# A change to a kernel

A Trainium2 kernel in Tile for eight cores. Each change is traced through the code before it is run; then its result is given, and at the end why.

## The reference

~~~python
import math
import jax, jax.numpy as jnp
from jax import lax
import numpy as np
D_MODEL = 1024
BATCH = 1
SEQ = 1024
DEPTH = 1
CHUNK = 64
Q_BLOCK = 128
SPARSE_Q_BLOCK = 64
D_MIX = D_MODEL
A_HEADS = 4
A_QK_DIM = 64
A_V_DIM = 2 * A_QK_DIM
A_WIDTH = A_HEADS * A_V_DIM
A_QK_WIDTH = A_HEADS * 2 * A_QK_DIM
B_HEADS = 8
B_HEAD_DIM = 64
B_WIDTH = B_HEADS * B_HEAD_DIM
IDX_HEADS = 4
IDX_DIM = 64
TOPK_MAX = 256
N_BUCKETS = 32
MAX_DISTANCE = 128
N_BIAS_HEADS = A_HEADS + B_HEADS
EPS = 1e-6
SPLIT_SIZES = (A_QK_WIDTH, A_QK_WIDTH, A_WIDTH, A_WIDTH,
               B_WIDTH, B_WIDTH, B_WIDTH, B_WIDTH,
               IDX_HEADS * IDX_DIM, IDX_DIM, IDX_HEADS)
D_IN_PROJ = sum(SPLIT_SIZES)
kernel_name = "hybrid_diffattn_dsa_streaming_block"
def rmsnorm(x, w):
    xf = x.astype(jnp.float32)
    y = xf * lax.rsqrt(jnp.mean(xf * xf, axis=-1, keepdims=True) + EPS)
    return (y * w.astype(jnp.float32)).astype(x.dtype)
def t5_bucket(rel):
    nb = N_BUCKETS // 2
    ret = jnp.where(rel > 0, nb, 0)
    n = jnp.abs(rel)
    max_exact = nb // 2
    nf = jnp.maximum(n, 1).astype(jnp.float32)
    large = max_exact + (jnp.log(nf / max_exact) / math.log(MAX_DISTANCE / max_exact)
                         * (nb - max_exact)).astype(jnp.int32)
    large = jnp.minimum(large, nb - 1)
    return ret + jnp.where(n < max_exact, n, large)
def diff_attention(q1, q2, k1, k2, v, lam, bias_table):
    B, S, H, dv = v.shape
    pos = jnp.arange(S, dtype=jnp.int32)
    scale = A_QK_DIM ** -0.5
    def block(i):
        start = i * Q_BLOCK
        qb1 = lax.dynamic_slice_in_dim(q1, start, Q_BLOCK, axis=1)
        qb2 = lax.dynamic_slice_in_dim(q2, start, Q_BLOCK, axis=1)
        qpos = start + jnp.arange(Q_BLOCK, dtype=jnp.int32)
        rel = pos[None, :] - qpos[:, None]
        bias = jnp.transpose(bias_table[t5_bucket(rel)], (2, 0, 1)).astype(jnp.float32)
        allowed = (pos[None, :] // CHUNK) <= (qpos[:, None] // CHUNK)
        def probs(qb, k):
            s = jnp.einsum('bqhd,bkhd->bhqk', qb, k).astype(jnp.float32) * scale + bias
            s = jnp.where(allowed, s, -jnp.inf)
            return jax.nn.softmax(s, axis=-1)
        p = probs(qb1, k1) - lam * probs(qb2, k2)
        return jnp.einsum('bhqk,bkhd->bqhd', p.astype(v.dtype), v)
    out = lax.map(block, jnp.arange(S // Q_BLOCK))
    return jnp.transpose(out, (1, 0, 2, 3, 4)).reshape(B, S, H, dv)
def dsa_attention(q, k, v, iq, ik, iw, bias_table, k_sel):
    B, S, H, D = v.shape
    pos = jnp.arange(S, dtype=jnp.int32)
    scale = D ** -0.5
    idx_scale = (IDX_HEADS ** -0.5) * (IDX_DIM ** -0.5)
    gather = jax.vmap(lambda kk, ss: kk[ss])
    def block(i):
        start = i * SPARSE_Q_BLOCK
        qb = lax.dynamic_slice_in_dim(q, start, SPARSE_Q_BLOCK, axis=1)
        iqb = lax.dynamic_slice_in_dim(iq, start, SPARSE_Q_BLOCK, axis=1)
        iwb = lax.dynamic_slice_in_dim(iw, start, SPARSE_Q_BLOCK, axis=1)
        qpos = start + jnp.arange(SPARSE_Q_BLOCK, dtype=jnp.int32)
        allowed = (pos[None, :] // CHUNK) <= (qpos[:, None] // CHUNK)
        idx_logits = jnp.einsum('bqhd,bkd->bqhk', iqb, ik).astype(jnp.float32)
        score = jnp.einsum('bqh,bqhk->bqk', iwb.astype(jnp.float32) * idx_scale,
                           jax.nn.relu(idx_logits))
        score = jnp.where(allowed[None], score, -jnp.inf)
        _, sel = lax.top_k(score, k_sel)
        valid = (sel // CHUNK) <= (qpos[None, :, None] // CHUNK)
        kg = gather(k, sel)
        vg = gather(v, sel)
        s = jnp.einsum('bqhd,bqkhd->bhqk', qb, kg).astype(jnp.float32) * scale
        rel = sel - qpos[None, :, None]
        bias = jnp.transpose(bias_table[t5_bucket(rel)], (0, 3, 1, 2)).astype(jnp.float32)
        s = jnp.where(valid[:, None], s + bias, -jnp.inf)
        p = jax.nn.softmax(s, axis=-1)
        return jnp.einsum('bhqk,bqkhd->bqhd', p.astype(v.dtype), vg)
    out = lax.map(block, jnp.arange(S // SPARSE_Q_BLOCK))
    return jnp.transpose(out, (1, 0, 2, 3, 4)).reshape(B, S, H, D)
def hybrid_layer(x, norm_w, w_in, w_out, lq1, lk1, lq2, lk2, subln_w, rel_bias, layer_idx):
    B, S, _ = x.shape
    h = rmsnorm(x, norm_w)
    proj = jnp.einsum('bsd,de->bse', h, w_in)
    split_at = np.cumsum(SPLIT_SIZES)[:-1].tolist()
    aq, ak, av, ag, bq, bk, bv, bg, iq, ik, iw = jnp.split(proj, split_at, axis=-1)
    aq = aq.reshape(B, S, A_HEADS, 2, A_QK_DIM)
    ak = ak.reshape(B, S, A_HEADS, 2, A_QK_DIM)
    av = av.reshape(B, S, A_HEADS, A_V_DIM)
    lambda_init = 0.8 - 0.6 * math.exp(-0.3 * layer_idx)
    lam = (jnp.exp(jnp.sum(lq1.astype(jnp.float32) * lk1.astype(jnp.float32)))
           - jnp.exp(jnp.sum(lq2.astype(jnp.float32) * lk2.astype(jnp.float32)))
           + lambda_init)
    ao = diff_attention(aq[..., 0, :], aq[..., 1, :], ak[..., 0, :], ak[..., 1, :], av,
                        lam, rel_bias[:, :A_HEADS])
    ao = rmsnorm(ao, subln_w) * (1.0 - lambda_init)
    ao = ao.reshape(B, S, A_WIDTH) * jax.nn.silu(ag)
    k_sel = min(TOPK_MAX, S // 4)
    bo = dsa_attention(bq.reshape(B, S, B_HEADS, B_HEAD_DIM),
                       bk.reshape(B, S, B_HEADS, B_HEAD_DIM),
                       bv.reshape(B, S, B_HEADS, B_HEAD_DIM),
                       iq.reshape(B, S, IDX_HEADS, IDX_DIM), ik, iw,
                       rel_bias[:, A_HEADS:], k_sel)
    bo = bo.reshape(B, S, B_WIDTH) * jax.nn.silu(bg)
    y = jnp.einsum('bse,ed->bsd', jnp.concatenate([ao, bo], axis=-1), w_out)
    return x + y
def setup_float32(seed: int = 0) -> dict:
    key = jax.random.key(0)
    ks = jax.random.split(key, 12)
    f32 = jnp.float32
    x = jax.random.normal(ks[0], (BATCH, SEQ, D_MODEL), f32)
    norm_w = 1.0 + 0.01 * jax.random.normal(ks[1], (DEPTH, D_MODEL), f32)
    w_in = jax.random.normal(ks[2], (DEPTH, D_MODEL, D_IN_PROJ), f32) * D_MODEL ** -0.5
    w_out = jax.random.normal(ks[3], (DEPTH, D_MIX, D_MODEL), f32) * D_MIX ** -0.5
    lambda_q1 = 0.1 * jax.random.normal(ks[4], (DEPTH, A_QK_DIM), f32)
    lambda_k1 = 0.1 * jax.random.normal(ks[5], (DEPTH, A_QK_DIM), f32)
    lambda_q2 = 0.1 * jax.random.normal(ks[6], (DEPTH, A_QK_DIM), f32)
    lambda_k2 = 0.1 * jax.random.normal(ks[7], (DEPTH, A_QK_DIM), f32)
    subln_w = 1.0 + 0.01 * jax.random.normal(ks[8], (DEPTH, A_V_DIM), f32)
    rel_bias = 0.5 * jax.random.normal(ks[9], (N_BUCKETS, N_BIAS_HEADS), f32)
    final_norm_w = 1.0 + 0.01 * jax.random.normal(ks[10], (D_MODEL,), f32)
    return {"x": x, "norm_w": norm_w, "w_in": w_in, "w_out": w_out,
            "lambda_q1": lambda_q1, "lambda_k1": lambda_k1,
            "lambda_q2": lambda_q2, "lambda_k2": lambda_k2,
            "subln_w": subln_w, "rel_bias": rel_bias, "final_norm_w": final_norm_w}
def reference_float32(x, norm_w, w_in, w_out, lambda_q1, lambda_k1, lambda_q2, lambda_k2,
              subln_w, rel_bias, final_norm_w):
    for l in range(DEPTH):
        x = hybrid_layer(x, norm_w[l], w_in[l], w_out[l], lambda_q1[l], lambda_k1[l],
                         lambda_q2[l], lambda_k2[l], subln_w[l], rel_bias, l)
    return rmsnorm(x, final_norm_w)
_drawn_inputs = setup_float32
def setup_float32(seed=0):
    import zlib
    import numpy as np
    out = dict(_drawn_inputs(seed))
    spreads = {}
    factors = {'norm_w': 6.452,
     'lambda_k1': 5.597,
     'lambda_q2': 5.953,
     'subln_w': 8.0,
     'final_norm_w': 5.843}
    for name, (base, spread) in spreads.items():
        noise = np.random.default_rng([zlib.crc32(name.encode()), seed]).standard_normal(out[name].shape)
        drawn = base * np.exp(spread * noise) if base else spread * noise
        out[name] = __import__('jax').numpy.asarray(drawn.astype(out[name].dtype))
    for name, factor in factors.items():
        out[name] = (out[name] * factor).astype(out[name].dtype)
    return out
def setup_inputs():
    return {k: jnp.asarray(v).astype(jnp.bfloat16) for k, v in setup_float32(0).items()}
def reference(**inputs):
    out = reference_float32(**{k: v.astype(jnp.float32) for k, v in inputs.items()})
    return jax.tree.map(lambda v: v.astype(jnp.bfloat16), out)
~~~

## The kernel

This version passes the check below. Lines that stand in the diff are not repeated here, as marked.

~~~python
from contextlib import ExitStack
import numpy as np
import ml_dtypes
import concourse.bass as bass
from concourse import mybir
from concourse.libnrt import PhysicalAddress
from concourse.replica_groups import get_dma_mask_from_physical, logical_to_physical_core_id
F32 = mybir.dt.float32
F16 = mybir.dt.float16
BF = mybir.dt.bfloat16
ACT = mybir.ActivationFunctionType
ALU = mybir.AluOpType
AX = mybir.AxisListType
GROUPS = [list(range(8))]
BUCKET_STEPS = [(-90, 14), (-63, 13), (-45, 12), (-31, 11), (-22, 10), (-15, 9), (-11, 8), (-7, 7), (-6, 6),
                (-5, 5), (-4, 4), (-3, 3), (-2, 2), (-1, 1), (0, 0), (1, 17), (2, 18), (3, 19), (4, 20), (5, 21),
# ... lines 17 to 25 stand in the diff
    return {}
def _bucket_onehot():
    rel = np.arange(-255, 129)
    b = np.full(rel.shape, 15)
    for start, v in BUCKET_STEPS:
        b[rel >= start] = v
    e = np.zeros((32, rel.size), np.float32)
# ... lines 33 to 52 stand in the diff
    V, S, G, T, D = nc.vector, nc.scalar, nc.gpsimd, nc.tensor, nc.sync
    x, w_in, w_out = ins["x"], ins["w_in"], ins["w_out"]
    out = outs[0]
    eye = np.eye(128, dtype=np.float32)
    c_idh = nc.inline_tensor(np.concatenate([eye, eye[::-1]], 1).astype(np.float16), "c_idh")
    c_oneh = nc.inline_tensor(_bucket_onehot(), "c_oneh")
    c_row = nc.inline_tensor(_row_table(), "c_row")
    c_iota = nc.inline_tensor(np.broadcast_to(np.arange(1024, dtype=np.float16), (128, 1024)).copy(), "c_iota")
    bias_dram = nc.dram_tensor("bias_scratch", [12, 384], F16)
    pid_s = nc.sync.partition_id()
    pid_t = nc.tensor.partition_id()
    wv = w_in[0].rearrange("(k p) e -> p k e", p=128)
    with tc.sbuf_pool(name="per", bufs=1) as per, tc.sbuf_pool(name="wk", bufs=2) as wk, \
            tc.sbuf_pool(name="sm", bufs=4) as sm:
        early = ExitStack()
        ps = early.enter_context(tc.psum_pool(name="ps", bufs=2))
        pt = early.enter_context(tc.psum_pool(name="pt", bufs=2))
        po = early.enter_context(tc.psum_pool(name="po", bufs=2))
        def P(shape, dt, name, tag=None):
            return per.tile(shape, dt, name=name, tag=tag or name)
        xown = P([128, 1024], BF, "xown")
        D.dma_start(out=xown[:], in_=x[0][bass.ds(pid_s * 128, 128), :])
        nwb = P([128, 1024], BF, "nwb", "g_nwb")
        D.dma_start(out=nwb[:], in_=ins["norm_w"][0].partition_broadcast(128))
        idhx = P([128, 256], F16, "idhx")
        D.dma_start(out=idhx[:], in_=c_idh[:, :])
        idh, exh = idhx[:, 0:128], idhx[:, 128:256]
# ... lines 80 to 86 stand in the diff
        oneh = P([32, 384], BF, "oneh")
        D.dma_start(out=oneh[:], in_=c_oneh[:, :])
        relb = P([32, 12], BF, "relb")
        D.dma_start(out=relb[:], in_=ins["rel_bias"][:, :])
        wkq = P([128, 8, 256], BF, "wkq")
        for dst, off in ((0, OFF["bk"]), (64, OFF["ak"]), (128, OFF["bq"]), (192, OFF["aq"])):
# ... lines 93 to 100 stand in the diff
        S.copy(out=bsb[:], in_=pb[0:12, 0:384])
        D.dma_start(out=bias_dram[:, :], in_=bsb[:])
        junk = wk.tile([128, 1024], BF, name="junk")
        r_ = P([128, 1], F32, "r_")
        S.activation(out=junk[:], in_=xown[:], func=ACT.Square, accum_out=r_[:])
        V.tensor_scalar(out=r_[:], in0=r_[:], scalar1=1.0 / 1024, scalar2=1e-6, op0=ALU.mult, op1=ALU.add)
        G.tensor_tensor(out=r_[:], in0=r_[:], in1=mhalf[:, 0:1], op=ALU.pow)
        h32 = P([128, 1024], F32, "h32", "g_h32")
        hhi = P([128, 1024], F16, "hhi", "g_hhi")
        hlo = P([128, 1024], F16, "hlo", "g_hlo")
        hT = P([128, 8, 128], F16, "hT")
        lT = P([128, 8, 128], F16, "lT", "g_lT")
        tph = pt.tile([128, 8, 128], F16, name="tp", tag="t")
        tpl = pt.tile([128, 8, 128], F16, name="tp", tag="t")
        for n in range(2):
            sl = slice(n * 512, (n + 1) * 512)
            V.scalar_tensor_tensor(out=h32[:, sl], in0=xown[:, sl], scalar=r_[:], in1=nwb[:, sl], op0=ALU.mult, op1=ALU.mult)
            S.copy(out=hhi[:, sl], in_=h32[:, sl])
            for k in range(n * 4, n * 4 + 4):
                T.transpose(tph[:, k, :], hhi[:, k * 128:(k + 1) * 128], idh)
            V.tensor_tensor(out=hlo[:, sl], in0=h32[:, sl], in1=hhi[:, sl], op=ALU.subtract)
            V.tensor_copy(out=hT[:, n * 4:n * 4 + 4, :], in_=tph[:, n * 4:n * 4 + 4, :])
            for k in range(n * 4, n * 4 + 4):
                T.transpose(tpl[:, k, :], hlo[:, k * 128:(k + 1) * 128], idh)
            S.copy(out=lT[:, n * 4:n * 4 + 4, :], in_=tpl[:, n * 4:n * 4 + 4, :])
        kp = po.tile([128, 512], F32, name="o")
        for g, src in enumerate((hT, lT)):
            for k in range(8):
                T.matmul(kp[:, 0:68], lhsT=src[:, k, :], rhs=widx[:, k, 256:324], start=(g == 0 and k == 0), stop=(g == 1 and k == 7))
        khl = P([128, 128], F16, "khl")
        iw = P([128, 4], F32, "iw")
        S.copy(out=khl[:, 0:64], in_=kp[:, 0:64])
        V.tensor_tensor(out=khl[:, 64:128], in0=kp[:, 0:64], in1=khl[:, 0:64], op=ALU.subtract)
        V.tensor_copy(out=iw[:], in_=kp[:, 64:68])
        tpk = pt.tile([128, 8, 128], F16, name="tp", tag="t")
        T.transpose(tpk[:, 0, :], khl[:], idh)
        kidx = P([128, 128], F16, "kidx")
        V.tensor_copy(out=kidx[:], in_=tpk[:, 0, :])
        KA3 = P([128, 8, 128], F16, "KA")
        KA = KA3[:].rearrange("p r f -> p (r f)")
        hA, hB = P([128, 8, 512], F16, "hA"), P([128, 8, 512], F16, "hB")
        with tc.collective(replica_groups=GROUPS, shared_outs=[KA3[:], hA[:], hB[:]], sems=3) as cc:
            ra, rb, rc = cc.sems
            ib = cc.remote_dma_broadcast_einops(hA[:], hT[:, 0:4, :].rearrange("p k q -> p (k q)"), remote_sem=rb, repeat="R p f -> S p R f")
            ia = cc.remote_dma_broadcast_einops(KA3[:], kidx[:], remote_sem=ra, repeat="R p f -> S p R f")
            ic = cc.remote_dma_broadcast_einops(hB[:], hT[:, 4:8, :].rearrange("p k q -> p (k q)"), remote_sem=rc, repeat="R p f -> S p R f")
            cc.wait_inc(rb, ib, acquire=[hA[:]])
            cc.wait_inc(ra, ia, acquire=[KA3[:]])
            cc.wait_inc(rc, ic, acquire=[hB[:]])
        hv = [t_[:].rearrange("p r (k q) -> p r k q", k=4) for t_ in (hA, hB)]
        wo = P([128, 8, 1024], BF, "wo")
        wvg = P([128, 8, 320], BF, "wvg")
        G.tensor_copy(out=wvg[:, 0, 0:1], in_=hB[:, 0, 0:1])
        for dst, n, off in ((0, 128, (pid_s // 2) * 128 + OFF["av"]), (128, 64, pid_s * 64 + OFF["bv"]),
                            (192, 64, pid_s * 64 + OFF["ag"]), (256, 64, pid_s * 64 + OFF["bg"])):
            D.dma_start(out=wvg[:, :, dst:dst + n], in_=wv[:, :, bass.ds(off, n)])
        hank = P([128, 256], F16, "hank")
        src = bias_dram[bass.ds(pid_s // 2, 1), :]
        D.dma_start(out=hank[:], in_=bass.AP(src.tensor, src.offset, [[1, 128], [1, 256]]))
        G.memset(hank[64:128, 192:256], NEG)
        bd = bias_dram[:, :]
        hankB = P([128, 8, 256], F16, "hankB")
        D.dma_start(out=hankB[:], in_=bass.AP(bd.tensor, 4 * 384, [[1, 128], [384, 8], [1, 256]]))
        lamt = P([128, 4, 64], BF, "lamt")
        subw = P([128, 128], BF, "subw")
        fnw = P([128, 1024], BF, "fnw")
        G.tensor_copy(out=subw[:, 0:1], in_=hB[:, 0, 0:1])
        G.tensor_copy(out=fnw[:, 0:1], in_=hB[:, 0, 0:1])
        G.tensor_copy(out=wo[:, 0, 0:1], in_=hB[:, 0, 0:1])
        D.dma_start(out=subw[:], in_=ins["subln_w"][0].partition_broadcast(128))
        D.dma_start(out=wo[:], in_=w_out[0].rearrange("(k p) e -> p k e", p=128))
        D.dma_start(out=fnw[:], in_=ins["final_norm_w"][:].partition_broadcast(128))
        qp = po.tile([128, 512], F32, name="o")
        for g, src in enumerate((hT, lT)):
            for k in range(8):
                T.matmul(qp[:, 0:256], lhsT=src[:, k, :], rhs=widx[:, k, 0:256], start=(g == 0 and k == 0), stop=(g == 1 and k == 7))
        qd = P([128, 4, 128], F16, "qd")
        ql = P([128, 4, 64], F16, "ql")
        q3 = qp[:, 0:256].rearrange("p (h d) -> p h d", h=4)
        S.copy(out=qd[:, :, 0:64], in_=q3)
        S.copy(out=qd[:, :, 64:128], in_=q3)
        V.tensor_tensor(out=ql[:], in0=q3, in1=qd[:, :, 0:64], op=ALU.subtract)
        tpq = pt.tile([128, 8, 128], F16, name="tp", tag="t")
        for h in range(4):
            T.transpose(tpq[:, h, :], qd[:, h, :], idh)
            T.transpose(tpq[0:64, 4 + h, :], ql[:, h, :], idh)
        QA = P([128, 4, 128], F16, "QA")
        QB = P([64, 4, 128], F16, "QB")
        V.tensor_copy(out=QA[:], in_=tpq[:, 0:4, :])
        S.copy(out=QB[:], in_=tpq[0:64, 4:8, :])
        ext = P([128, 1], F32, "ext")
        V.scalar_tensor_tensor(out=ext[:], in0=khl[:, 0:1], scalar=0.0, in1=rowt[:, 0:1], op0=ALU.mult, op1=ALU.add)
        pen = P([128, 1024], F32, "pen")
        V.tensor_scalar(out=pen[:], in0=iota[:], scalar1=ext[:], scalar2=-1e30, op0=ALU.is_ge, op1=ALU.mult)
        alw = P([128, 1024], BF, "alw")
        V.tensor_scalar(out=alw[:], in0=iota[:], scalar1=ext[:], scalar2=None, op0=ALU.is_lt)
        sc = P([128, 1024], F32, "sc", "g_sc")
        eq = P([128, 1024], F16, "eq", "g_hhi")
        s1, s2 = P([128, 2], F32, "s1"), P([128, 2], F32, "s2")
        for n in range(2):
            sl = slice(n * 512, (n + 1) * 512)
            for h in range(4):
                lp = po.tile([128, 512], F32, name="o") if h % 2 else pt.tile([128, 512], F32, name="tp", tag="t")
                T.matmul(lp[:], lhsT=QA[:, h, :], rhs=KA[:, sl], start=True, stop=False)
                T.matmul(lp[:], lhsT=QB[:, h, :], rhs=KA[0:64, sl], start=False, stop=True)
                rl = wk.tile([128, 512], F32, name="rl", bufs=3)
                S.activation(out=rl[:], in_=lp[:], func=ACT.Relu)
                V.scalar_tensor_tensor(out=sc[:, sl], in0=rl[:], scalar=iw[:, h:h + 1], in1=(sc if h else pen)[:, sl], op0=ALU.mult, op1=ALU.add)
            scm = wk.tile([128, 512], F32, name="rl", bufs=3)
            V.scalar_tensor_tensor(out=scm[:], in0=sc[:, sl], scalar=1.0, in1=alw[:, sl], op0=ALU.mult, op1=ALU.mult, accum_out=s1[:, n:n + 1])
# ... lines 211 to 274 stand in the diff
            for n in range(2):
                for k in range(8):
                    T.matmul(pp[:, n * 512:(n + 1) * 512], lhsT=wkq[:, k, c0:c0 + 128], rhs=hv[k // 4][:, n * 4:n * 4 + 4, k % 4, :], start=(k == 0), stop=(k == 7))
            S.activation(out=dst[:], in_=pp[:], func=ACT.Copy, scale=sc_)
        kAll = P([64, 8, 1024], F16, "kAll", "g_kAll")
        qAll = P([64, 8, 128], F16, "qAll")
        with tc.collective(replica_groups=GROUPS, shared_outs=[kAll[:], qAll[:]], sems=2) as cc:
            ra, rb = cc.sems
            ia = cc.remote_dma_broadcast_einops(kAll[:], kT[0:64, :], remote_sem=ra, repeat="R p f -> S p R f")
            ib = cc.remote_dma_broadcast_einops(qAll[:], qT[0:64, :].rearrange("p (s f) -> p s f", s=8), remote_sem=rb, rearrange="R p S f -> S p R f")
            cc.wait_inc(ra, ia, acquire=[kAll[:]])
            cc.wait_inc(rb, ib, acquire=[qAll[:]])
        vv = P([128, 8, 128], F16, "vv")
        vB = P([128, 8, 64], F16, "vB")
        sendA = P([128, 8, 256], F16, "sendA")
        for u in range(4):
            pv = ps.tile([128, 1024], F32, name="s")
            p3 = pv[:].rearrange("p (a f) -> p a f", a=2)
            for i in range(2):
                for k in range(8):
                    T.matmul(p3[:, i, 0:320], lhsT=hv[k // 4][:, 2 * u + i, k % 4, :], rhs=wvg[:, k, :], start=(k == 0), stop=(k == 7))
            tt = slice(2 * u, 2 * u + 2)
            th = sm.tile([128, 2, 128], F16, name="th")
            S.activation(out=th[:], in_=p3[:, :, 192:320], func=ACT.Tanh, scale=0.5)
            S.copy(out=vv[:, tt, :], in_=p3[:, :, 0:128])
            S.copy(out=vB[:, tt, :], in_=p3[:, :, 128:192])
            V.scalar_tensor_tensor(out=sendA[:, tt, 128:256], in0=th[:], scalar=1.0, in1=p3[:, :, 192:320], op0=ALU.add, op1=ALU.mult)
        vAll = P([128, 8, 512], F16, "vAll")
        with tc.collective(replica_groups=GROUPS, shared_outs=[vAll[:]], sems=1) as cc:
# ... lines 304 to 310 stand in the diff
        G.tensor_tensor(out=lpr[:], in0=lamt[:, 0::2, :], in1=lamt[:, 1::2, :], op=ALU.mult)
        lsum = P([128, 2], F32, "lsum")
        V.tensor_reduce(out=lsum[:], in_=lpr[:], axis=AX.X, op=ALU.add)
        lexp = P([128, 2], F32, "lexp")
        S.activation(out=lexp[:], in_=lsum[:], func=ACT.Exp)
        nlam = P([128, 1], F32, "nlam")
        V.tensor_scalar(out=nlam[:], in0=lexp[:, 1:2], scalar1=lexp[:, 0:1], scalar2=-0.2, op0=ALU.subtract, op1=ALU.add)
        sw = P([128, 128], F32, "sw")
        G.tensor_scalar(out=sw[:], in0=subw[:], scalar1=0.4, scalar2=0.0, op0=ALU.mult, op1=ALU.add)
        early.close()
        late = ExitStack()
        ps = late.enter_context(tc.psum_pool(name="ps2", bufs=3))
        pt = late.enter_context(tc.psum_pool(name="pt2", bufs=2))
        for i in range(8):
            w = (i + 1) * 128
            sp = ps.tile([128, 1024], F32, name="s")
            b0 = max(0, (i - 1) * 128)
            for c0 in range(0, w, 512):
                c1 = min(w, c0 + 512)
                a0, a1 = max(b0, c0), min(w, c1)
                T.matmul(sp[:, c0:c1], lhsT=qT[64:128, i * 128:(i + 1) * 128], rhs=kT[64:128, c0:c1], start=True, stop=a1 <= a0)
                if a1 > a0:
                    h0 = a0 - (i - 1) * 128
                    T.matmul(sp[:, a0:a1], lhsT=exh, rhs=hank[:, h0:h0 + a1 - a0], start=False, stop=True)
            nm = sm.tile([128, 1], F32, name="nm")
            V.tensor_reduce(out=nm[:], in_=sp[:, 0:w], axis=AX.X, op=ALU.max, negate=True)
            pr = wk.tile([128, 1024], F16, name="pr")
            su = sm.tile([128, 1], F32, name="su")
            S.activation(out=pr[:, 0:w], in_=sp[:, 0:w], func=ACT.Exp, bias=nm[:], accum_out=su[:])
            rs = sm.tile([128, 1], F32, name="rs")
            V.reciprocal(out=rs[:], in_=su[:])
            tp = pt.tile([128, 8, 128], F16, name="tp", tag="t")
            for j in range(i + 1):
                T.transpose(tp[:, j, :], pr[:, j * 128:(j + 1) * 128], idh)
            pT = wk.tile([128, 8, 128], F16, name="pT")
            S.copy(out=pT[:, 0:i + 1, :], in_=tp[:, 0:i + 1, :])
            op = pt.tile([128, 512], F32, name="op", tag="t")
            for j in range(i + 1):
                T.matmul(op[:, 0:128], lhsT=pT[:, j, :], rhs=vv[:, j, :], start=(j == 0), stop=(j == i))
            S.activation(out=sendA[:, i, 0:128], in_=op[:, 0:128], func=ACT.Copy, scale=rs[:])
        recvA = P([128, 8, 256], F16, "recvA", "g_widx")
        with tc.collective(replica_groups=GROUPS, shared_outs=[recvA[:]], sems=1) as cc:
            (ra,) = cc.sems
            ia = cc.remote_dma_broadcast_einops(recvA[:], sendA[:], remote_sem=ra, rearrange="R p S f -> S p R f")
            cc.wait_inc(ra, ia, acquire=[recvA[:]])
        mixA, mixB = P([128, 4, 128], F16, "mixA"), P([128, 8, 64], F16, "mixB")
        mT = P([128, 8, 128], F16, "mT")
        ad, asq = P([128, 4, 128], F32, "ad", "g_lT"), P([128, 4, 128], F32, "asq", "g_nwb")
        ams, gs = P([128, 4], F32, "ams"), P([128, 4, 128], F32, "gs", "g_hhi")
        sps, nms, sus, rss, prs, tps, pTs, ops = ([None] * 8 for _ in range(8))
        yps = []
        def b_scores(h):
            sp = sps[h] = ps.tile([128, 1024], F32, name="s")
            for n in range(2):
                T.matmul(sp[:, n * 512:(n + 1) * 512], lhsT=qAll[:, h, :], rhs=kAll[:, h, n * 512:(n + 1) * 512], start=True, stop=False)
            for w_ in range(2):
                T.matmul(sp[:, bass.ds(((pid_t + 7 + w_) % 8) * 128, 128)], lhsT=exh, rhs=hankB[:, h, w_ * 128:(w_ + 1) * 128], start=False, stop=False)
        def b_mask(h):
            for n in range(2):
                T.matmul(sps[h][:, n * 512:(n + 1) * 512], lhsT=idh, rhs=msk[:, n * 512:(n + 1) * 512], start=False, stop=True)
        def b_max(h):
            nms[h] = sm.tile([128, 1], F32, name="nm")
            V.tensor_reduce(out=nms[h][:], in_=sps[h][:], axis=AX.X, op=ALU.max, negate=True)
        def b_exp(h):
            prs[h] = wk.tile([128, 1024], F16, name="pr")
            sus[h] = sm.tile([128, 1], F32, name="su")
            S.activation(out=prs[h][:], in_=sps[h][:], func=ACT.Exp, bias=nms[h][:], accum_out=sus[h][:])
        def b_transpose(h):
            tps[h] = pt.tile([128, 8, 128], F16, name="tp", tag="t")
            for j in range(8):
# ... lines 381 to 387 stand in the diff
                T.matmul(ops[h][:, 0:64], lhsT=pTs[h][:, j, :], rhs=vAll[:, h, j * 64:(j + 1) * 64], start=(j == 0), stop=(j == 7))
        def b_out(h):
            rs = sm.tile([128, 1], F32, name="rs")
            V.reciprocal(out=rs[:], in_=sus[h][:])
            if h < 4:
                V.tensor_scalar(out=mixB[:, h, :], in0=ops[h][:, 0:64], scalar1=rs[:], scalar2=None, op0=ALU.mult)
            else:
                V.scalar_tensor_tensor(out=mixB[:, h, :], in0=ops[h][:, 0:64], scalar=rs[:], in1=recvA[:, h, 192:256], op0=ALU.mult, op1=ALU.mult)
# ... lines 396 to 405 stand in the diff
        G.tensor_scalar(out=ad[:], in0=recvA[:, 1::2, 0:128], scalar1=nlam[:], scalar2=0.0, op0=ALU.mult, op1=ALU.add)
        G.tensor_tensor(out=ad[:], in0=ad[:], in1=recvA[:, 0::2, 0:128], op=ALU.add)
        G.tensor_tensor(out=asq[:], in0=ad[:], in1=ad[:], op=ALU.mult)
        for a in range(4):
            G.tensor_tensor(out=gs[:, a, :].rearrange("p (a b) -> p a b", a=2), in0=recvA[:, 2 * a:2 * a + 2, 128:192],
                            in1=sw[:].rearrange("p (a b) -> p a b", a=2), op=ALU.mult)
        def combine(step):
            if step == 1:
                V.tensor_reduce(out=ams[:], in_=asq[:], axis=AX.X, op=ALU.add)
                V.tensor_scalar(out=ams[:], in0=ams[:], scalar1=1.0 / 128, scalar2=1e-6, op0=ALU.mult, op1=ALU.add)
                G.tensor_tensor(out=ams[:], in0=ams[:], in1=mhalf[:, 0:4], op=ALU.pow)
# ... lines 417 to 432 stand in the diff
        ynr = P([128, 1], F32, "ynr")
        E_ = mybir.EngineType
        with tc.manual_schedule(engines={E_.PE, E_.DVE, E_.Activation}):
            for h in range(3):
                b_scores(h)
            for h in range(3):
                b_mask(h)
                b_max(h)
                if h < 2:
                    b_exp(h)
            b_transpose(0)
            for h in range(8):
                b_copy(h)
                if h + 2 < 8:
                    b_exp(h + 2)
                if h + 3 < 8:
# ... lines 449 to 463 stand in the diff
            for n in range(2):
                sl = slice(n * 512, (n + 1) * 512)
                junk = wk.tile([128, 1024], BF, name="junk")
                S.activation(out=junk[:, 0:512], in_=yp[:, sl], func=ACT.Square, accum_out=yss[:, n:n + 1])
                V.tensor_tensor(out=z[:, sl], in0=yp[:, sl], in1=fnw[:, sl], op=ALU.mult)
            V.tensor_scalar(out=ynr[:], in0=yss[:, 0:1], scalar1=yss[:, 1:2], scalar2=1.0 / 1024, op0=ALU.add, op1=ALU.mult)
            V.tensor_scalar(out=ynr[:], in0=ynr[:], scalar1=1e-6, scalar2=None, op0=ALU.add)
            G.tensor_tensor(out=ynr[:], in0=ynr[:], in1=mhalf[:, 0:1], op=ALU.pow)
            S.activation(out=yo[:, 512:1024], in_=z[:, 512:1024], func=ACT.Copy, scale=ynr[:])
            V.tensor_scalar(out=yo[:, 0:512], in0=z[:, 0:512], scalar1=ynr[:], scalar2=None, op0=ALU.mult)
        late.close()
        fin = P([128, 8, 1024], BF, "fin", "g_kAll")
        with tc.collective(replica_groups=GROUPS, shared_outs=[fin[:]], sems=2) as cc:
            ra, rb = cc.sems
            for arm in tc.SwitchCoreId([mybir.EngineType.Pool, mybir.EngineType.SP]):
                rank = arm.logical % 8
                node = arm.pa.node_id
                cores = [logical_to_physical_core_id(arm.logical - rank + r, node) for r in range(8)]
                masks = [get_dma_mask_from_physical(cores[r], cores[0]) for r in range(8)]
                near = [r for r in range(1, 8) if masks[r].bit_count() == 16]
                far = [r for r in range(1, 8) if r not in near]
                if rank:
                    root = PhysicalAddress.from_phys(cores[0], node_id=node)
                    cc.remote_dma(fin[:, rank, :], yo[:], remote_sem=ra if rank in near else rb, pid=root.pnc, routing_id=root.rid, dma_engine_mask=masks[rank])
                    continue
                cc.wait_entry_barrier(synchronizes=[fin[:]])
                D.dma_start(out=out[0, 0:128, :], in_=yo[:])
                for sem, ranks in ((ra, near), (rb, far)):
                    if ranks:
                        cc.wait_inc(sem, sum(masks[r].bit_count() for r in ranks), acquire=[fin[:, r, :] for r in ranks])
                    for r in ranks:
                        D.dma_start(out=out[0, r * 128:(r + 1) * 128, :], in_=fin[:, r, :])
~~~

## The check

Each version is built for the chip and then run in the instruction-level simulator with its race detector on. The run must end, and the outputs must be finite and agree with the reference within bounds. A version can fail by a data race, a semaphore race, a deadlock, NaN or inf, wrong values, a read of memory that it has not written, or a refusal by the build. The simulator fills memory that was never written with NaN and refuses most reads of bytes that still belong to an earlier tile. Tile gives a tile its slot at its first write; tiles of one tag take their slots in the order in which the code first writes them, while other ready work may be reordered; a deadlock over slots is found when the kernel is built. The race detector takes semaphore waits and drains, with what follows from them, as order. Queue order serves between TensorE's matmuls and transposes, except in the row-tile case below; on another engine it does not order a compute instruction's write after an earlier compute instruction's read, whatever the distance. It also counts as data races, when nothing orders them, two engines on one PSUM bank and 32-partition quadrant, reads included; two matmuls from different row tiles of one tiling mode into one bank and quadrant; and two Pool instructions in which different Q7 cores both read or both write the same 16 partitions, the cores being counted from each operand's start partition. A wait on an engine's compute instruction covers its earlier compute instructions. Most reads of SBUF or PSUM bytes last written under another tensor's name are refused, padding included.

## Change 1, to the kernel above

~~~diff
--- before.py
+++ after.py
@@ -17,9 +17,7 @@
                 (6, 22), (7, 23), (8, 24), (12, 25), (16, 26), (23, 27), (32, 28), (46, 29), (64, 30), (91, 31)]
 NEG = -60000.0
 OFF = dict(aq=0, ak=512, av=1024, ag=1536, bq=2048, bk=2560, bv=3072, bg=3584, idx=4096)
-ROUNDS = 8
-Z0 = 0.6
-OUTER = 33.0
+ROUNDS = 7
 SHR = 2.0 ** -40
 TIE = 1e-30
 def input_shard_spec():
@@ -33,20 +31,28 @@
     e[b, np.arange(rel.size)] += 1.0
     e[15, :] -= 1.0
     return e.astype(ml_dtypes.bfloat16)
-def _norm_ppf(q):
-    from statistics import NormalDist
-    return NormalDist().inv_cdf(q)
 def _row_table():
     R = ROUNDS
-    tab = np.zeros((8, 128, 4 + 2 * R), np.float32)
+    ulp = 2.0 ** -16
+    steps = [65540]
+    for _ in range(R):
+        steps.append(-(-steps[-1] // 3))
+    steps = steps[1:] + steps[-1:]
+    tab = np.zeros((8, 128, 8 + 4 * R), np.float32)
     for c in range(8):
         for p in range(128):
             ext = c * 128 + 64 + (64 if p >= 64 else 0)
-            q = 1.0 - 256.0 / ext if ext > 256 else 0.02
-            tab[c, p, 0:3] = (ext, 1.0 / ext, _norm_ppf(min(max(q, 0.02), 0.98)) - Z0)
+            if ext > 256:
+                f = 256.0 / ext
+                a, b = 1.01 * np.sqrt(f / (1 - f)), 1.01 * np.sqrt((1 - f) / f)
+            else:
+                a, b = 17.0, 0.5
+            tab[c, p, 0:7] = (ext, -1.0 / ext, -(1 + 2e-6) / ext, 1.0 / (a + b), a / (a + b),
+                              steps[0] * ulp + ulp / 4, 2 * steps[0] * ulp + ulp / 4)
     for r in range(R):
-        tab[:, :, 4 + 2 * r] = 3.0 ** -r
-        tab[:, :, 5 + 2 * r] = 3.0 ** -r * (-2.0 / 3 if r < R - 1 else 0.01)
+        tab[:, :, 8 + 4 * r:10 + 4 * r] = steps[r] * ulp
+        for j in range(2):
+            tab[:, :, 10 + 4 * r + j] = (j + 1) * (steps[r + 1] - steps[r]) * ulp
     return tab
 def kernel(tc, ins, outs):
     nc = tc.nc
@@ -80,7 +86,7 @@
         widx = P([128, 8, 324], BF, "widx", "g_widx")
         D.dma_start(out=widx[:, :, 256:324], in_=wv[:, :, 4352:4420])
         D.dma_start(out=widx[:, :, 0:256], in_=wv[:, :, 4096:4352])
-        rowt = P([128, 4 + 2 * ROUNDS], F32, "rowt")
+        rowt = P([128, 8 + 4 * ROUNDS], F32, "rowt")
         D.dma_start(out=rowt[:], in_=c_row[bass.ds(pid_s, 1), :, :].rearrange("o p f -> (o p) f"))
         iota = P([128, 1024], F16, "iota")
         D.dma_start(out=iota[:], in_=c_iota[:, :])
@@ -93,8 +99,6 @@
             D.dma_start(out=wkq[:, :, dst:dst + 64], in_=wv[:, :, bass.ds(pid_s * 64 + off, 64)])
         mhalf = P([128, 8], F32, "mhalf")
         G.memset(mhalf[:], -0.5)
-        half = P([128, 1], F32, "half")
-        G.memset(half[:], 0.5)
         pb = po.tile([128, 512], F32, name="o")
         T.matmul(pb[0:12, 0:384], lhsT=relb[:], rhs=oneh[:], start=True, stop=True)
         bsb = P([12, 384], F16, "bsb")
@@ -211,64 +215,63 @@
             junk = wk.tile([128, 1024], BF, name="junk")
             S.activation(out=junk[:, 0:512], in_=scm[:], func=ACT.Square, accum_out=s2[:, n:n + 1])
             (V if n else G).tensor_scalar(out=eq[:, sl], in0=sc[:, sl], scalar1=0.0, scalar2=None, op0=ALU.is_equal)
-        mu, sg_ = P([128, 1], F32, "mu"), P([128, 1], F32, "sg_")
-        m2 = P([128, 1], F32, "m2")
-        G.tensor_scalar(out=mu[:], in0=s1[:, 0:1], scalar1=s1[:, 1:2], scalar2=rowt[:, 1:2], op0=ALU.add, op1=ALU.mult)
-        G.tensor_tensor(out=m2[:], in0=mu[:], in1=mu[:], op=ALU.mult)
-        G.tensor_scalar(out=sg_[:], in0=s2[:, 0:1], scalar1=s2[:, 1:2], scalar2=rowt[:, 1:2], op0=ALU.add, op1=ALU.mult)
-        G.tensor_scalar(out=sg_[:], in0=sg_[:], scalar1=m2[:], scalar2=1e-30, op0=ALU.subtract, op1=ALU.max)
-        G.tensor_tensor(out=sg_[:], in0=sg_[:], in1=half[:], op=ALU.pow)
-        cj = P([128, 1024], BF, "cj")
+        mu, ve, isd, off = (P([128, 1], F32, n_) for n_ in ("mu", "ve", "isd", "off"))
+        V.tensor_scalar(out=mu[:], in0=s1[:, 0:1], scalar1=s1[:, 1:2], scalar2=rowt[:, 1:2], op0=ALU.add, op1=ALU.mult)
+        V.tensor_scalar(out=ve[:], in0=s2[:, 0:1], scalar1=s2[:, 1:2], scalar2=rowt[:, 2:3], op0=ALU.add, op1=ALU.mult)
+        V.scalar_tensor_tensor(out=ve[:], in0=mu[:], scalar=mu[:], in1=ve[:], op0=ALU.mult, op1=ALU.add)
+        V.tensor_scalar(out=ve[:], in0=ve[:], scalar1=-1.0, scalar2=1e-30, op0=ALU.mult, op1=ALU.max)
+        G.tensor_tensor(out=isd[:], in0=ve[:], in1=mhalf[:, 0:1], op=ALU.pow)
+        V.tensor_scalar(out=isd[:], in0=isd[:], scalar1=rowt[:, 3:4], scalar2=None, op0=ALU.mult)
+        V.scalar_tensor_tensor(out=off[:], in0=mu[:], scalar=isd[:], in1=rowt[:, 4:5], op0=ALU.mult, op1=ALU.add)
+        u = P([128, 1024], F16, "u")
+        S.activation(out=u[:], in_=sc[:], func=ACT.Relu, scale=isd[:], bias=off[:])
+        cj = P([128, 1024], F16, "cj")
         zr = P([128, 1024], F16, "zr", "g_hlo")
-        V.tensor_tensor_scan(out=zr[:], data0=eq[:], data1=eq[:], initial=0.0, op0=ALU.add, op1=ALU.bypass)
         low = P([128, 1024], F32, "low", "g_h32")
         scp = P([128, 1024], F32, "scp")
-        G.tensor_scalar(out=low[:], in0=zr[:], scalar1=-TIE, scalar2=0.0, op0=ALU.mult, op1=ALU.add)
-        G.tensor_scalar(out=scp[:], in0=sc[:], scalar1=SHR, scalar2=0.0, op0=ALU.mult, op1=ALU.add)
-        G.tensor_tensor(out=scp[:], in0=scp[:], in1=low[:], op=ALU.add)
-        lo, t1, t2, w3, nb = (P([128, 1], F32, n_) for n_ in ("lo", "t1", "t2", "w3", "nb"))
-        b1, d_ = P([128, 1], F32, "b1"), P([128, 1], F32, "d_")
-        cc2, bb, kk, tq = (P([128, 2], F32, n_) for n_ in ("cc2", "bb", "kk", "tq"))
+        cc2, bb, tp_, tq = (P([128, 2], F32, n_) for n_ in ("cc2", "bb", "tp_", "tq"))
+        kk, nb, hi = P([128, 2], F32, "kk"), P([128, 1], F32, "nb"), P([128, 1], F32, "hi")
         G.memset(kk[:, 0:1], 768.0)
         G.memset(kk[:, 1:2], 512.0)
-        wt = P([128, 2 * ROUNDS], F32, "wt")
-        V.scalar_tensor_tensor(out=t1[:], in0=sg_[:], scalar=rowt[:, 2:3], in1=mu[:], op0=ALU.mult, op1=ALU.add)
-        V.scalar_tensor_tensor(out=t2[:], in0=sg_[:], scalar=2 * Z0, in1=t1[:], op0=ALU.mult, op1=ALU.add)
-        V.scalar_tensor_tensor(out=lo[:], in0=sg_[:], scalar=-OUTER, in1=t1[:], op0=ALU.mult, op1=ALU.add)
-        def probe(x1, x2):
-            V.tensor_scalar(out=cj[:], in0=sc[:], scalar1=x1, scalar2=None, op0=ALU.is_lt, op1=ALU.add, accum_out=cc2[:, 0:1])
+        def scan(q):
+            sl = slice(q * 256, (q + 1) * 256)
+            V.tensor_tensor_scan(out=zr[:, sl], data0=eq[:, sl], data1=eq[:, sl], initial=zr[:, q * 256 - 1:q * 256] if q else 0.0,
+                                 op0=ALU.add, op1=ALU.bypass)
+        tc_ = rowt[:, 5:7]
+        for r in range(ROUNDS):
+            V.tensor_scalar(out=cj[:], in0=u[:], scalar1=tc_[:, 0:1], scalar2=None, op0=ALU.is_lt, op1=ALU.add, accum_out=cc2[:, 0:1])
             jk = wk.tile([128, 1024], BF, name="junk")
-            S.activation(out=jk[:], in_=sc[:], func=ACT.Sign, bias=x2, scale=-1.0, accum_out=cc2[:, 1:2])
-        probe(t1[:], t2[:])
-        V.tensor_tensor(out=bb[:], in0=cc2[:], in1=kk[:], op=ALU.is_le)
-        V.tensor_tensor(out=d_[:], in0=bb[:, 0:1], in1=bb[:, 1:2], op=ALU.subtract)
-        V.tensor_scalar(out=b1[:], in0=bb[:, 0:1], scalar1=OUTER, scalar2=None, op0=ALU.mult)
-        V.tensor_scalar(out=w3[:], in0=d_[:], scalar1=(2 * Z0 - OUTER) / 3, scalar2=OUTER / 3, op0=ALU.mult, op1=ALU.add)
-        V.scalar_tensor_tensor(out=b1[:], in0=bb[:, 1:2], scalar=2 * Z0, in1=b1[:], op0=ALU.mult, op1=ALU.add)
-        V.tensor_scalar(out=wt[:], in0=rowt[:, 4:4 + 2 * ROUNDS], scalar1=w3[:], scalar2=sg_[:], op0=ALU.mult, op1=ALU.mult)
-        V.scalar_tensor_tensor(out=lo[:], in0=b1[:], scalar=sg_[:], in1=lo[:], op0=ALU.mult, op1=ALU.add)
-        V.tensor_tensor(out=t1[:], in0=lo[:], in1=wt[:, 0:1], op=ALU.add)
-        for r in range(ROUNDS):
-            V.tensor_scalar(out=tq[:], in0=wt[:, 2 * r:2 * r + 2], scalar1=t1[:], scalar2=None, op0=ALU.add)
-            probe(t1[:], tq[:, 0:1])
+            S.activation(out=jk[:], in_=u[:], func=ACT.Sign, bias=tc_[:, 1:2], scale=-1.0, accum_out=cc2[:, 1:2])
+            G.tensor_tensor(out=tp_[:], in0=tc_, in1=rowt[:, 10 + 4 * r:12 + 4 * r], op=ALU.add)
+            if 1 <= r < 5:
+                scan(r - 1)
             V.scalar_tensor_tensor(out=bb[:], in0=cc2[:], scalar=1.0, in1=kk[:], op0=ALU.mult, op1=ALU.is_le, accum_out=nb[:])
-            V.scalar_tensor_tensor(out=t1[:], in0=nb[:], scalar=wt[:, 2 * r:2 * r + 1], in1=tq[:, 1:2], op0=ALU.mult, op1=ALU.add)
+            V.scalar_tensor_tensor(out=tq[:], in0=rowt[:, 8 + 4 * r:10 + 4 * r], scalar=nb[:], in1=tp_[:], op0=ALU.mult, op1=ALU.add)
+            tc_ = tq[:]
+            if r == 0:
+                G.tensor_scalar(out=scp[:], in0=sc[:], scalar1=SHR, scalar2=0.0, op0=ALU.mult, op1=ALU.add)
+            if r == 4:
+                G.tensor_scalar(out=low[:], in0=zr[:], scalar1=-TIE, scalar2=0.0, op0=ALU.mult, op1=ALU.add)
+                G.tensor_tensor(out=scp[:], in0=scp[:], in1=low[:], op=ALU.add)
+        jk = wk.tile([128, 1024], BF, name="junk")
         chi = P([128, 1], F32, "chi")
-        V.tensor_scalar(out=cj[:], in0=sc[:], scalar1=t1[:], scalar2=None, op0=ALU.is_ge, op1=ALU.add, accum_out=chi[:])
-        V.scalar_tensor_tensor(out=low[:], in0=cj[:], scalar=-1.0, in1=scp[:], op0=ALU.mult, op1=ALU.add)
+        S.activation(out=jk[:], in_=u[:], func=ACT.Sign, bias=tq[:, 0:1], scale=-1.0, accum_out=chi[:])
+        V.scalar_tensor_tensor(out=low[:], in0=u[:], scalar=tq[:, 0:1], in1=scp[:], op0=ALU.is_ge, op1=ALU.subtract, reverse1=True)
         need, nd, ex = P([128, 1], F32, "need"), P([128, 1], F32, "nd"), P([128, 1], F32, "ex")
-        V.tensor_scalar(out=need[:], in0=chi[:], scalar1=-1.0, scalar2=255.0, op0=ALU.mult, op1=ALU.add)
+        V.tensor_scalar(out=need[:], in0=chi[:], scalar1=0.5, scalar2=-257.0, op0=ALU.mult, op1=ALU.add)
+        V.tensor_scalar(out=nd[:], in0=need[:], scalar1=7.0, scalar2=0.0, op0=ALU.min, op1=ALU.max)
+        V.tensor_tensor(out=ex[:], in0=nd[:], in1=need[:], op=ALU.subtract)
+        V.tensor_scalar(out=ex[:], in0=ex[:], scalar1=TIE, scalar2=None, op0=ALU.mult)
         m8 = P([128, 8], F32, "m8")
         V.max(out=m8[:], in_=low[:])
-        V.tensor_scalar(out=nd[:], in0=need[:], scalar1=7.0, scalar2=None, op0=ALU.min)
-        V.tensor_tensor(out=ex[:], in0=nd[:], in1=need[:], op=ALU.subtract)
-        V.tensor_scalar(out=ex[:], in0=ex[:], scalar1=TIE, scalar2=None, op0=ALU.mult)
         sel8 = P([128, 8], F32, "sel8")
         thr = P([128, 1], F32, "thr")
         V.scalar_tensor_tensor(out=sel8[:], in0=iota[:, 0:8], scalar=nd[:], in1=m8[:], op0=ALU.is_equal, op1=ALU.mult, accum_out=thr[:])
         V.tensor_scalar(out=thr[:], in0=thr[:], scalar1=ex[:], scalar2=-1e17, op0=ALU.add, op1=ALU.max)
         msk = P([128, 1024], BF, "msk")
-        V.tensor_scalar(out=msk[:], in0=scp[:], scalar1=thr[:], scalar2=NEG, op0=ALU.is_lt, op1=ALU.mult)
+        for n in range(2):
+            sl = slice(n * 512, (n + 1) * 512)
+            V.tensor_scalar(out=msk[:, sl], in0=scp[:, sl], scalar1=thr[:], scalar2=NEG, op0=ALU.is_lt, op1=ALU.mult)
         qT, kT = P([128, 1024], F16, "qT"), P([128, 1024], F16, "kT")
         for dst, c0, sc_ in ((kT, 0, 1.0), (qT, 128, 0.125)):
             pp = ps.tile([128, 1024], F32, name="s")
@@ -304,7 +307,7 @@
             (ra,) = cc.sems
             ia = cc.remote_dma_broadcast_einops(vAll[:], vB[:].rearrange("p t f -> p (t f)"), remote_sem=ra, repeat="R p f -> S p R f")
             cc.wait_inc(ra, ia, acquire=[vAll[:]])
-        G.tensor_copy(out=lamt[:, :, 0:1], in_=wt[:, 0:4].unsqueeze(2))
+        G.tensor_copy(out=lamt[:, :, 0:1], in_=tq[:, 0:1].unsqueeze(2).to_broadcast([128, 4, 1]))
         for i, nme in enumerate(("lambda_q1", "lambda_k1", "lambda_q2", "lambda_k2")):
             D.dma_start(out=lamt[:, i, :], in_=ins[nme][0].partition_broadcast(128))
         lpr = P([128, 2, 64], F32, "lpr")
@@ -381,7 +384,7 @@
                 T.transpose(tps[h][:, j, :], prs[h][:, j * 128:(j + 1) * 128], idh)
         def b_copy(h):
             pTs[h] = wk.tile([128, 8, 128], F16, name="pT")
-            (V.tensor_copy if h == 7 else S.copy)(out=pTs[h][:], in_=tps[h][:])
+            (V.tensor_copy if h in (2, 5, 6, 7) else S.copy)(out=pTs[h][:], in_=tps[h][:])
         def b_values(h):
             ops[h] = pt.tile([128, 512], F32, name="op", tag="t")
             for j in range(8):
@@ -396,10 +399,12 @@
         def project(n, k):
             for k_ in k:
                 T.matmul(yps[0][:, n * 512:(n + 1) * 512], lhsT=mT[:, k_, :], rhs=wo[:, k_, n * 512:(n + 1) * 512], start=False, stop=(k_ == 7))
-        def turn(src, k0, n, scale):
-            t_ = pt.tile([128, 8, 128], F16, name="tp", tag="t")
+        def turn(src, k0, n):
+            t_ = ps.tile([128, 8, 128], F16, name="s")
             for j in range(n):
                 T.transpose(t_[:, j, :], src[:, j * 128:(j + 1) * 128], idh)
+            return t_
+        def turned(t_, k0, n, scale):
             S.activation(out=mT[:, k0:k0 + n, :], in_=t_[:, 0:n, :], func=ACT.Copy, scale=scale)
         mixBf = mixB[:].rearrange("p a b -> p (a b)")
         mixAf = mixA[:].rearrange("p a b -> p (a b)")
@@ -417,16 +422,6 @@
                 G.tensor_tensor(out=gs[:], in0=gs[:], in1=ad[:], op=ALU.mult)
             if step == 3:
                 V.tensor_tensor(out=mixA[:], in0=gs[:], in1=ams[:].unsqueeze(2).to_broadcast([128, 4, 128]), op=ALU.mult)
-            if step == 4:
-                turn(mixAf, 0, 4, 1.0)
-                V.tensor_tensor(out=mixB[:, 0:4, :], in0=mixB[:, 0:4, :], in1=recvA[:, 0:4, 192:256], op=ALU.mult)
-                yps.append(ps.tile([128, 1024], F32, name="s"))
-            if step in (5, 6):
-                n = step - 5
-                T.matmul(yps[0][:, n * 512:(n + 1) * 512], lhsT=idh, rhs=xown[:, n * 512:(n + 1) * 512], start=True, stop=False)
-                project(n, range(0, 4))
-            if step == 5:
-                turn(mixBf, 4, 2, 0.5)
         yss = P([128, 2], F32, "yss")
         z = P([128, 1024], F32, "z", "g_sc")
         yo = P([128, 1024], BF, "yo", "g_hlo")
@@ -449,15 +444,30 @@
                     b_scores(h + 3)
                     b_mask(h + 3)
                     b_max(h + 3)
+                if h == 5:
+                    yps.append(ps.tile([128, 1024], F32, name="s"))
+                    for n in range(2):
+                        T.matmul(yps[0][:, n * 512:(n + 1) * 512], lhsT=idh, rhs=xown[:, n * 512:(n + 1) * 512], start=True, stop=False)
+                if h in (6, 7):
+                    project(h - 6, range(0, 4))
                 if h == 7:
-                    for n in range(2):
-                        project(n, range(4, 6))
+                    project(0, range(4, 6))
                 b_values(h)
                 b_out(h)
                 if h + 1 < 8:
                     b_transpose(h + 1)
                 combine(h)
-            turn(mixBf[:, 256:512], 6, 2, 0.5)
+                if h == 4:
+                    V.tensor_tensor(out=mixB[:, 0:4, :], in0=mixB[:, 0:4, :], in1=recvA[:, 0:4, 192:256], op=ALU.mult)
+                if h == 5:
+                    tA = turn(mixAf, 0, 4)
+                    turned(tA, 0, 4, 1.0)
+                if h == 6:
+                    tB = turn(mixBf, 4, 2)
+                    turned(tB, 4, 2, 0.5)
+            project(1, range(4, 6))
+            tB = turn(mixBf[:, 256:512], 6, 2)
+            turned(tB, 6, 2, 0.5)
             for n in range(2):
                 project(n, range(6, 8))
             yp = yps[0]
~~~

### Trace

1. The diff in order.
- Constants and `_row_table`: `ROUNDS = 7`, table width `8 + 4 * R` = 36 columns; `Z0`, `OUTER`, `_norm_ppf` go.
- `rowt` widens from 20 to 36 floats; `half` goes.
- Threshold search: new `mu, ve, isd, off, u, tp_, hi`; `cj` becomes F16; `wt, lo, t1, t2` and others go; `zr` is scanned in four pieces; `msk` is written in two halves.
- `lamt` is pre-written from `tq` instead of `wt`.
- `b_copy` uses VectorE for heads 2, 5, 6, 7.
- `turn` takes a slot of tag "s" in `ps2` (3 slots of two banks) instead of "t"; `turned` does the copy.
- `combine` loses steps 4 to 6; the projection is redistributed over iterations 5 to 7 and the tail.

2. Table indices. `steps` starts at 65540 and gives 21847, 7283, 2428, 810, 270, 90, 30; `steps[1:] + steps[-1:]` has 8 entries. For r = 6 the columns are 32:34 and 34:36 and `steps[7]` exists, equal to `steps[6]`, so the last increment is 0. The width 36 is exact. Does any printed line still use `half`, `wt`, `OUTER` or `t1`? Each printed use is removed or replaced, `wt` in the `lamt` line included.

3. Moments. `rowt[:, 1:2]` is -1/ext, so `mu` is minus the mean. `ve` is -(1+2e-6)E2 + mean², and `scalar1=-1.0 ... ALU.max` turns it into the variance, at least 1e-30. `isd` is var^-0.5/(a+b), `off` is -mean·isd + a/(a+b). So `u` = (z + a)/(a + b), clipped at 0. Can the 256th value fall outside [0, 1]? For ext > 256 the a and b are the one-sided moment bounds of a quantile times 1.01, so it cannot. Masked scores near -1e30 times an ordinary `isd` stay finite and Relu gives 0. |z| is at most 32, so F16 does not overflow.

4. Search recurrence. Start: `tc_` = lo + step, lo + 2·step with lo = 0. Round 0: `tp_` adds (j+1)(7283-21847) ulp; `tq` adds 21847·nb. That gives lo' + 7283 and lo' + 14566. A middle round, r = 3: 810 goes to 270 likewise. Round 6 adds 0, so `tq[:, 0:1]` = lo' + 30 ulp, the upper end of the last bracket. The tests are count(u<t) ≤ 768 and Sign sum 2·count-1024 ≤ 512, the same test, so `nb` counts moves correctly. Three of each new step cover the old one by the ceiling division.

5. Final selection. `chi` = 1024 - 2·hi, and `need` = 0.5·chi - 257 = 255 - hi. `low` with `op1=ALU.subtract, reverse1=True` is `scp` minus the indicator, the old value. The builder's acceptance of that keyword on this call is not decided by printed lines. The last bracket is 30/65536 wide; F16 spacing in [0.5, 1) is 32/65536, so it holds about one value of `u`. With ext = 1024 that is about 0.4 scores, well below 8.

6. Ties and short rows. For rows where the threshold is 0, about one score in sixteen is exactly 0 (all four Relu zero). At ext = 512 that is about 32 zeros, so `need` may exceed 7. Then `nd` = 7 and `ex` = (7-need)·TIE lowers the eighth value by the needed number of ties, and `low` carries -TIE·`zr`; the old rule holds. For ext = 64, all valid `u` exceed (17-8)/17.5 = 0.51; lo stays 0, hi = 64, need = 191, `m8` holds -9e17, and `thr` is clamped to -1e17, keeping all valid keys. For ext = 256, z ≥ -16 gives u ≥ 0.057 and masked count 768 ≤ 768 allows moves, so the search ends at the smallest valid key. The values close.

7. Scan in pieces. `scan(r - 1)` runs for r = 1 to 4, q = 0 to 3. `initial=zr[:, q * 256 - 1:q * 256]` is a [P,1] F16 scalar; the Trainium skill's VectorE page allows a [P,1] operand at its own dtype, and counts to 1024 are exact in F16. Is the last column read stale? That page warns of exactly this same-engine read-after-write without a wait; here `zr` is a tracked tile, so its write and read get a dependency. `low` reads all of `zr` at r = 4, after `scan(3)`.

8. Writers and readers of the loop. `cc2` column 0 is written by VectorE, column 1 by ScalarE; `bb` reads both. GpSimd reads `tq`, VectorE rewrites it after consuming `tp_`; all are tracked. All operands begin at partition 0, so neither quadrant nor Q7-core overlap arises. GpSimd touches only SBUF here. `u` is rebound by `for u in range(4)` only after `low` was formed. `hi` is created and never touched; a tile takes its slot at first write, so it should take none, though the printed lines do not show how the builder treats it.

9. `lamt`. `tq[:, 0:1]` is [128,1], unsqueezed [128,1,1], broadcast to [128,4,1], matching `lamt[:, :, 0:1]`. `tq` is written; the DMAs overwrite all of `lamt` afterwards.

10. Space. `u` adds 2 KiB and `rowt` 64 bytes; a sum of the large printed tiles is about 165 KiB against 208 KiB. PSUM still has 3·2 + 2·1 = 8 banks.

11. Slots of tag "s" under manual order. Heads 0, 1, 2 take the three slots. Iteration h runs `b_exp(h + 2)` before `b_scores(h + 3)`, and head h was exponentiated earlier, so heads 3 to 7 reuse slots of heads 0 to 4. Iteration 5: `yps` takes head 5's slot, whose exp ran in iteration 3. `tA` takes head 6's (exp in iteration 4). Iteration 6: `tB` takes head 7's (exp in iteration 5). The tail `tB` takes `tA`'s, freed by `turned` in iteration 5. Could PE wait for something later in another queue? Every release precedes its claimant in program order, so no cycle forms.

12. Tag "t" and copies. `tps` and `ops` alternate over two slots: `tps[1]` follows the copy of head 0, `ops[1]` follows `b_out(0)`. With head 2's copy on VectorE, that copy waits for `b_transpose(2)` in iteration 1 and precedes `b_values(2)`; no cycle. The copy reads the whole tile, all eight blocks written.

13. Projection data. `mixA` is written by `combine(3)`, turned in iteration 5, used by `project(0, ...)` in iteration 6 and `project(1, ...)` in iteration 7. `mixB[:, 0:4]` is multiplied at h = 4, once, turned in iteration 6; `project(0, range(4, 6))` runs in 7, half 1 in the tail. The tail turn uses heads 4 to 7. Each half gets the `xown` matmul with `start=True` once, then k = 0 to 7, with stop at 7. Does a transpose clear `yps` bits? The PSUM page limits the clearing to the written bank; `tA` and `tB` sit in other slots, hence other banks.

14. Reads of the reused PSUM slot: `t_[:, 0:n, :]` takes exactly the n transposed blocks, n = 4 or 2, so nothing left by a score tile is read. The ScalarE copy is ordered after those transposes by the tile dependency.

15. Nothing printed fails. The riskiest new access is the claim of "s" slots by `yps`, `tA` and `tB`, closed by `b_exp(h + 2)`, and for the tail `tB` by `turned` in iteration 5, running before each claim. The remaining doubt lies in the `reverse1` keyword, the untouched `hi` tile and selection precision. The forecast is a pass.

Verdict before the run: it passes the check (chance of passing: 82 in 100).

### Result

The version passed the check.

## Why change 1 passed

A near version produced NaN or inf:

~~~text
concourse.bass_interp.WorkerFailure: Worker process crashed during simulation: 1 (exit code 1), 2 (exit code 1), 4 (exit code 1)
Worker 1 raised bass_rust.NonfiniteError: u_356 has 118784 nonfinite elements, 90.625%
(The other workers' errors are in this exception's `raised`, and on stderr.)
~~~

From that version to this one:

~~~diff
--- before.py
+++ after.py
@@ -18,5 +18,5 @@
 NEG = -60000.0
 OFF = dict(aq=0, ak=512, av=1024, ag=1536, bq=2048, bk=2560, bv=3072, bg=3584, idx=4096)
-ROUNDS = 8
+ROUNDS = 7
 SHR = 2.0 ** -40
 TIE = 1e-30
@@ -32,7 +32,4 @@
     e[15, :] -= 1.0
     return e.astype(ml_dtypes.bfloat16)
-def _norm_ppf(q):
-    from statistics import NormalDist
-    return NormalDist().inv_cdf(q)
 def _row_table():
     R = ROUNDS
@@ -49,10 +46,8 @@
                 f = 256.0 / ext
                 a, b = 1.01 * np.sqrt(f / (1 - f)), 1.01 * np.sqrt((1 - f) / f)
-                m = min(max(_norm_ppf(1 - f), -a), b)
             else:
-                a, b, m = 17.0, 0.5, -16.0
-            lo = -int(np.ceil((a + m) / (a + b) * 65536)) - 1
-            tab[c, p, 0:7] = (ext, -1.0 / ext, -(1 + 2e-6) / ext, 1.0 / (a + b), -m / (a + b),
-                              (lo + steps[0]) * ulp + ulp / 4, (lo + 2 * steps[0]) * ulp + ulp / 4)
+                a, b = 17.0, 0.5
+            tab[c, p, 0:7] = (ext, -1.0 / ext, -(1 + 2e-6) / ext, 1.0 / (a + b), a / (a + b),
+                              steps[0] * ulp + ulp / 4, 2 * steps[0] * ulp + ulp / 4)
     for r in range(R):
         tab[:, :, 8 + 4 * r:10 + 4 * r] = steps[r] * ulp
@@ -230,6 +225,5 @@
         V.scalar_tensor_tensor(out=off[:], in0=mu[:], scalar=isd[:], in1=rowt[:, 4:5], op0=ALU.mult, op1=ALU.add)
         u = P([128, 1024], F16, "u")
-        V.tensor_scalar(out=u[:, 0:576], in0=sc[:, 0:576], scalar1=isd[:], scalar2=off[:], op0=ALU.mult, op1=ALU.add)
-        S.activation(out=u[:, 576:1024], in_=sc[:, 576:1024], func=ACT.Identity, scale=isd[:], bias=off[:])
+        S.activation(out=u[:], in_=sc[:], func=ACT.Relu, scale=isd[:], bias=off[:])
         cj = P([128, 1024], F16, "cj")
         zr = P([128, 1024], F16, "zr", "g_hlo")
~~~

The place most likely to break is the write of `u`, an F16 tile, from `sc`. `pen` gives each disallowed key `-1e30`, so `sc` there stays near -1e30. The statistics avoid this because `scm` multiplies by `alw`, but `u` reads raw `sc`. Scaled by `isd`, the value is finite in fp32 but far below -65504, the lowest finite F16 value. `func=ACT.Relu` makes it 0 before the F16 write, which is also what the search needs: masked keys count as below every threshold.

The near version wrote `u[:, 0:576]` with mult and add, and `u[:, 576:1024]` with `ACT.Identity`. Nothing clipped, so masked columns overflowed. The message names `u_356` with 118784 elements, 90.625%. That is exactly the masked area for c = 0 in `_row_table`: 64·(1024-64) + 64·(1024-128) = 64·1856 = 118784 of 131072. The message says worker 1; c = 1 would give 102400, so how worker numbers map to c is not shown. The deciding rule is the range of the F16 output, read from the code and confirmed by the message. Of the other hunks only the offset enters `u`, and it moves by at most about 1, negligible beside the scaled -1e30; the thresholds and `ROUNDS` act after `u` is written.

On a chip. No chip run of this version is shown, and a pass in the simulator leaves that open.

The trace in hindsight. The forecast was right. Step 3 decided it: "Masked scores near -1e30 times an ordinary `isd` stay finite and Relu gives 0." The last step nevertheless named the "s" slots as the riskiest access.

Step 6 is false in part: "`m8` holds -9e17, and `thr` is clamped to -1e17". At ext = 64 the 64 valid keys have `low` = `scp` - 1, about -1, above the masked -9e17; so `m8` is about -1, `thr` about -1, and no clamp acts. Valid keys are still kept. Step 1 also lists `mu` as new, but the version before the change already had a tile `mu`, holding the mean with the opposite sign; nothing rests on it.

The run settles the doubts left in steps 5 and 8: `reverse1=True` was accepted and the unwritten `hi` did no harm. Selection precision held for these inputs.

To carry over. When a value derived from a masked score moves into an F16 tile, check the masked entries against F16's range and find the clip that acts before the write, such as the `ACT.Relu` here.
